# A change to a kernel

A Trainium2 kernel in Tile for eight cores. Each change is traced through the code before it is run; then its result is given, and at the end why.

## The inputs

From the reference program:

~~~python
D_MODEL = 1024
BATCH = 1
SEQ = 512
DEPTH = 1
HEAD_DIM = 64
D_MIX = D_MODEL
SWA_WIDTH = D_MIX // 2
MOBA_WIDTH = D_MIX - SWA_WIDTH
SWA_Q_HEADS = SWA_WIDTH // HEAD_DIM
SWA_KV_HEADS = 2
SWA_KV_WIDTH = SWA_KV_HEADS * HEAD_DIM
MOBA_HEADS = MOBA_WIDTH // HEAD_DIM
N_HEADS_TOTAL = SWA_Q_HEADS + MOBA_HEADS
WINDOW = 128
SWA_BLOCK = 128
MOBA_BLOCK = 256
MOBA_TOPK = 3
MOBA_QCHUNK = 32
NUM_BUCKETS = 32
MAX_DISTANCE = 1024
PLE_DIM = 256
RMS_EPS = 1e-6
IN_SPLITS = (SWA_WIDTH, SWA_KV_WIDTH, SWA_KV_WIDTH, SWA_WIDTH,
             MOBA_WIDTH, MOBA_WIDTH, MOBA_WIDTH, MOBA_WIDTH)
IN_COLS = sum(IN_SPLITS)
kernel_name = "hybrid_swa_sink_moba_t5bias_ple"
_drawn_inputs = setup_float32
def setup_float32(seed: int = 0) -> dict:
    key = jax.random.key(0)
    ks = jax.random.split(key, 12)
    f32 = jnp.float32
    return {
        "x": jax.random.normal(ks[0], (BATCH, SEQ, D_MODEL), f32),
        "p": jax.random.normal(ks[1], (DEPTH, BATCH, SEQ, PLE_DIM), f32),
        "norm_in": 1.0 + 0.02 * jax.random.normal(ks[2], (DEPTH, D_MODEL), f32),
        "w_in": jax.random.normal(ks[3], (DEPTH, D_MODEL, IN_COLS), f32) * D_MODEL ** -0.5,
        "sinks": 0.5 * jax.random.normal(ks[4], (DEPTH, SWA_Q_HEADS), f32),
        "rel_bias": 0.5 * jax.random.normal(ks[5], (NUM_BUCKETS, N_HEADS_TOTAL), f32),
        "w_out": jax.random.normal(ks[6], (DEPTH, D_MIX, D_MODEL), f32) * D_MIX ** -0.5,
        "ple_norm": 1.0 + 0.02 * jax.random.normal(ks[7], (DEPTH, D_MODEL), f32),
        "w_ple_gate": jax.random.normal(ks[8], (DEPTH, D_MODEL, D_MODEL), f32) * D_MODEL ** -0.5,
        "w_ple_proj": jax.random.normal(ks[9], (DEPTH, PLE_DIM, D_MODEL), f32) * (0.5 * PLE_DIM ** -0.5),
        "final_norm": 1.0 + 0.02 * jax.random.normal(ks[10], (D_MODEL,), f32),
    }
def setup_float32(seed=0):
    import zlib
    import numpy as np
    out = dict(_drawn_inputs(seed))
    spreads = {}
    factors = {'norm_in': 8.0,
     'sinks': 54.619,
     'ple_norm': 64.0,
     'final_norm': 8.539,
     'p': 7.411,
     'w_ple_gate': 8.0,
     'w_ple_proj': 7.444}
    for name, (base, spread) in spreads.items():
        noise = np.random.default_rng([zlib.crc32(name.encode()), seed]).standard_normal(out[name].shape)
        drawn = base * np.exp(spread * noise) if base else spread * noise
        out[name] = __import__('jax').numpy.asarray(drawn.astype(out[name].dtype))
    for name, factor in factors.items():
        out[name] = (out[name] * factor).astype(out[name].dtype)
    return out
def setup_inputs():
    return {k: jnp.asarray(v).astype(jnp.bfloat16) for k, v in setup_float32(0).items()}
~~~

## The kernel

This version passes the check below.

~~~python
import math
import numpy as np
import ml_dtypes
import concourse.bass as bass
import concourse.tile as tile
from concourse import mybir
from concourse.kernels.custom_comms.operand import get_peer_info
from concourse.libnrt import PhysicalAddress, logical_to_physical_core_id
F32 = mybir.dt.float32
BF = mybir.dt.bfloat16
F16 = mybir.dt.float16
F32R = mybir.dt.float32r
ALU = mybir.AluOpType
ACTF = mybir.ActivationFunctionType
AX = mybir.AxisListType
GROUPS = [list(range(8))]
NEG = -1.0e30
EPS = 1e-6
MS = 1.0 / 64.0
def input_shard_spec():
    return {}
def _bucket(d):
    n = max(int(d), 0)
    if n < 16:
        return n
    v = np.float32(np.log(np.float32(n) / np.float32(16))) / np.float32(math.log(1024 / 16)) * np.float32(16)
    return min(16 + int(v), 31)
def _onehots():
    oh = np.zeros((33, 1024), np.float32)
    for y in range(640):
        d = 511 - y
        if d >= 0:
            oh[_bucket(d), y] = 1.0
        else:
            oh[32, y] = NEG
    for y in range(384):
        d = 255 - y
        if 0 <= d < 128:
            oh[_bucket(d), 640 + y] = 1.0
        else:
            oh[32, 640 + y] = NEG
    return oh.astype(ml_dtypes.bfloat16)
def _consts():
    c = np.zeros((128, 256), np.float32)
    c[:, 0:128] = np.eye(128)
    c[:, 128:256] = np.eye(128)[::-1]
    return c.astype(ml_dtypes.bfloat16)
def kernel(tc, ins, outs):
    nc = tc.nc
    x = ins["x"][0]
    p = ins["p"][0][0]
    w_in = ins["w_in"][0]
    w_out = ins["w_out"][0]
    w_gate = ins["w_ple_gate"][0]
    w_proj = ins["w_ple_proj"][0]
    out = outs[0][0]
    oh_d = nc.inline_tensor(_onehots(), "bias_onehot")
    cst_d = nc.inline_tensor(_consts(), "const_mats")
    rv_d = nc.dram_tensor("rv_scratch", [1024], BF)
    engs = {mybir.EngineType.PE, mybir.EngineType.Activation, mybir.EngineType.DVE,
            mybir.EngineType.Pool, mybir.EngineType.SP}
    with (
        tc.sbuf_pool(name="sb", bufs=1) as sb,
        tc.sbuf_pool(name="att", bufs=2) as att,
        tc.psum_pool(name="ps", bufs=1) as ps,
        tc.manual_schedule(engines=engs),
    ):
        def bank(i, shape, dt, name):
            return ps.tile(shape, dt, name=name, tag="b%d" % i)
        def warm(b_, n_, w=512):
            w_ = bank(b_, [128, 512], F32, "wrm")
            for _ in range(n_):
                nc.tensor.matmul(w_[:, 0:w], zt[:, 0:128], zt[:, 0:w], start=True, stop=True)
        def hold(dma, after):
            tc.add_manual_dep(dma.ins, after.ins.name, mybir.DependencyInfo(mybir.DependencyClass.Sync, mybir.DependencyReason.DATA), reason="keep the DMA engines free for the exchange")
        tab = sb.tile([33, 16], BF, name="tab")
        nc.vector.memset(tab[:], 1.0)
        zt = sb.tile([128, 512], BF, name="zt")
        nc.vector.memset(zt[:], 0.0)
        tl = sb.tile([128, 1], F32, name="tl")
        nc.scalar.activation(tl[:], zt[:, 0:1], ACTF.Exp)
        nc.scalar.dma_start(out=tab[0:32, :], in_=ins["rel_bias"][:, :])
        oh = sb.tile([33, 1024], BF, name="oh")
        nc.scalar.dma_start(out=oh[:], in_=oh_d[:, :])
        gg = sb.tile([16, 128], BF, name="gg")
        nc.gpsimd.dma_start(out=gg[0:8, :], in_=ins["norm_in"][0].rearrange("(k p) -> k p", p=128))
        nc.gpsimd.dma_start(out=gg[8:16, :], in_=ins["ple_norm"][0].rearrange("(k p) -> k p", p=128))
        cst = sb.tile([128, 256], BF, name="cst")
        nc.sync.dma_start(out=cst[:], in_=cst_d[:, :])
        xs = sb.tile([128, 4, 1024], BF, name="xs")
        for t in range(4):
            nc.sync.dma_start(out=xs[:, t, :], in_=x[t * 128:(t + 1) * 128, :])
        pid = nc.sync.partition_id()
        warm(7, 6)
        ident = cst[:, 0:128]
        anti = cst[:, 128:256]
        pidg = nc.gpsimd.partition_id()
        tc2 = sb.tile([33, 2], BF, name="tc2")
        nc.gpsimd.tensor_copy(out=tc2[:].rearrange("p (s o) -> p s o", o=1),
                              in_=tab[:].rearrange("p (s h) -> p s h", s=2)[:, :, bass.ds(pidg, 1)])
        id32 = sb.tile([128, 128], F32, name="id32")
        nc.gpsimd.tensor_copy(out=id32[:], in_=ident)
        id16 = sb.tile([128, 128], F16, name="id16")
        nc.gpsimd.tensor_copy(out=id16[:], in_=ident)
        mhalf = sb.tile([128, 4], F32, name="mhalf")
        nc.gpsimd.memset(mhalf[:], -0.5)
        sel = sb.tile([4, 4, 128], F32R, name="sel")
        nc.gpsimd.tensor_copy(out=sel[:], in_=ident[0:4, 0:4].unsqueeze(2).broadcast_to([4, 4, 128]))
        idm = sb.tile([32, 32], BF, name="idm")
        nc.gpsimd.tensor_scalar(out=idm[:], in0=cst[0:32, 0:32], scalar1=MS, scalar2=None, op0=ALU.mult)
        sink = sb.tile([128, 8], BF, name="sink")
        nc.gpsimd.dma_start(out=sink[:], in_=ins["sinks"][0:1, :].broadcast_to([128, 8]))
        W = sb.tile([128, 8, 8, 64], BF, name="W")
        SEG = [(0, 1), (1280, 1), (512, 4), (1792, 1), (768, 1), (2816, 1), (640, 4), (2304, 1)]
        def load_w(s):
            o, dv = SEG[s]
            h = pid if dv == 1 else pid // 4
            nc.sync.dma_start(
                out=W[:, :, s, :],
                in_=w_in[:, o:o + 512 // dv].rearrange("(k p) c -> p k c", p=128)[:, :, bass.ds(h * 64, 64)],
            )
        TB = sb.tile([128, 512], BF, name="TB")
        TS = sb.tile([128, 257], BF, name="TS")
        rvc = sb.tile([128, 8], F32, name="rvc")
        rv = sb.tile([8, 128], BF, name="rv")
        wo = sb.tile([128, 8, 1024], BF, name="wo")
        wg = sb.tile([128, 8, 1024], BF, name="wg")
        wp = sb.tile([128, 2, 1024], BF, name="wp")
        xm = sb.tile([32, 2, 1024], BF, name="xm")
        pm = sb.tile([32, 2, 256], BF, name="pm")
        fn = sb.tile([128, 256], BF, name="fn")
        xg = sb.tile([128, 8, 512], F16, name="xg")
        ss = sb.tile([128, 5], F32, name="ss")
        sqj = sb.tile([128, 1024], BF, name="sqj")
        sqj2 = sb.tile([128, 1024], BF, name="sqj2")
        rm = sb.tile([128, 4], F32, name="rm")
        r1 = sb.tile([128, 4], F32, name="r1")
        rh = sb.tile([128, 4], F32, name="rh")
        rT = sb.tile([4, 128], F32R, name="rT")
        rbc = sb.tile([128, 512], F32, name="rbc")
        gf = sb.tile([128, 16], F32, name="gf")
        xt = [bank(k, [128, 2, 512], BF, "xt%d" % k) for k in range(4)]
        def xpose(t, ks=range(8)):
            for k in ks:
                nc.tensor.transpose(xt[k // 2][:, k % 2, t * 128:(t + 1) * 128], xs[:, t, k * 128:(k + 1) * 128], ident)
        def sq_act(t, c0, c1, o):
            nc.scalar.activation(sqj[:, c0:c1], xs[:, t, c0:c1], ACTF.Square, accum_out=ss[:, o:o + 1])
        def sq_dve(t, c0, c1, o):
            nc.vector.scalar_tensor_tensor(
                out=sqj2[:, c0:c1], in0=xs[:, t, c0:c1], scalar=1.0, in1=xs[:, t, c0:c1],
                op0=ALU.mult, op1=ALU.mult, accum_out=ss[:, o:o + 1])
        xpose(0)
        sq_act(0, 0, 1024, 0)
        sq_dve(1, 0, 1024, 1)
        xpose(1)
        rvp = bank(6, [128, 8], F32, "rvp")
        for j in range(8):
            h = 1 if j < 5 else 0
            nc.tensor.matmul(rvp[:, j:j + 1], oh[:, j * 128:(j + 1) * 128], tc2[:, h:h + 1], start=(j == 0), stop=True, skip_group_check=True)
        gps = bank(4, [128, 16], BF, "gps")
        nc.tensor.transpose(gps[:], gg[:], ident[0:16, 0:16])
        nc.vector.tensor_copy(out=rvc[:], in_=rvp[:])
        nc.vector.tensor_copy(out=gf[:], in_=gps[:])
        xpose(2, range(0, 5))
        rvt = bank(5, [8, 128], F32, "rvt")
        nc.tensor.transpose(rvt[:], rvc[:], id32[:])
        nc.vector.tensor_copy(out=rv[:], in_=rvt[:])
        xpose(2, range(5, 8))
        sq_act(2, 0, 1024, 2)
        xpose(3)
        sq_dve(3, 0, 512, 3)
        sq_act(3, 512, 1024, 4)
        warm(7, 3)
        for s in range(3):
            load_w(s)
        nc.sync.dma_start(out=rv_d[:].rearrange("(a b) -> a b", a=8), in_=rv[:])
        for s in range(3, 5):
            load_w(s)
        rva = rv_d[:]
        nc.sync.dma_start(out=TB[:], in_=bass.AP(rva.tensor, 0, [[1, 128], [1, 512]]))
        nc.sync.dma_start(out=TS[:, 0:256], in_=bass.AP(rva.tensor, 640, [[1, 128], [1, 256]]))
        for s in range(5, 8):
            load_w(s)
        for k in range(0, 8, 4):
            for h in range(2):
                nc.sync.dma_start(
                    out=wo[h * 64:(h + 1) * 64, k:k + 4],
                    in_=w_out[h * 512 + k * 64:h * 512 + (k + 4) * 64, :].rearrange("(s p) n -> p s n", p=64),
                )
        nc.sync.dma_start(out=xm[:], in_=x.rearrange("(c n) f -> n c f", c=2)[bass.ds(pid * 32, 32)])
        nc.sync.dma_start(out=pm[:], in_=p.rearrange("(c n) f -> n c f", c=2)[bass.ds(pid * 32, 32)])
        for q in range(4):
            nc.sync.dma_start(
                out=fn[q * 32:(q + 1) * 32, :],
                in_=ins["final_norm"][q * 256:(q + 1) * 256].unsqueeze(0).broadcast_to([32, 256]),
            )
        gates = []
        for k in range(8):
            gates.append(nc.sync.dma_start(out=wg[:, k, :], in_=w_gate[k * 128:(k + 1) * 128, :]))
        for k in range(2):
            nc.sync.dma_start(out=wp[:, k, :], in_=w_proj[k * 128:(k + 1) * 128, :])
        KO = [0, 2, 1, 3, 4, 6, 5, 7]
        for n_, k in enumerate(KO):
            src = xt[k // 2][:, k % 2, :]
            if k in (0, 1, 6):
                nc.scalar.activation(xg[:, k, :], src, ACTF.Copy, scale=gf[:, k:k + 1])
            else:
                nc.vector.tensor_scalar(out=xg[:, k, :], in0=src, scalar1=gf[:, k:k + 1], scalar2=None, op0=ALU.mult)
            if n_ == 1:
                nc.vector.tensor_tensor(out=ss[:, 3:4], in0=ss[:, 3:4], in1=ss[:, 4:5], op=ALU.add)
                nc.vector.tensor_scalar(out=rm[:], in0=ss[:, 0:4], scalar1=1.0 / 1024, scalar2=EPS, op0=ALU.mult, op1=ALU.add)
                nc.gpsimd.tensor_tensor(out=r1[:], in0=rm[:], in1=mhalf[:], op=ALU.pow)
                nc.gpsimd.tensor_copy(out=TS[:, 256:257], in_=sink[:, bass.ds(pidg, 1)])
        qT = sb.tile([128, 512], F16, name="qT")
        kT = sb.tile([128, 512], F16, name="kT")
        qps = bank(4, [128, 512], F32, "qps")
        kps = [bank(5, [128, 256], F32, "kps0"), bank(7, [128, 256], F32, "kps1")]
        for k in KO:
            nc.tensor.matmul(qps[:], W[:, k, 0:2, :].rearrange("p a b -> p (a b)"), xg[:, k, :], start=(k == KO[0]), stop=(k == KO[-1]))
            if k == KO[-2]:
                rtp = bank(6, [4, 128], F32, "rtp")
                nc.tensor.transpose(rtp[:], r1[:], id32[:])
                nc.vector.tensor_copy(out=rT[:], in_=rtp[:])
        rbp = bank(0, [128, 512], F32, "rbp")
        for t in range(4):
            nc.tensor.matmul(rbp[:, t * 128:(t + 1) * 128], sel[:, t, :], rT[:], start=True, stop=True)
        nc.scalar.copy(rbc[:], rbp[:])
        for c in range(2):
            for k in KO:
                nc.tensor.matmul(kps[c][:], W[:, k, 2:4, :].rearrange("p a b -> p (a b)"), xg[:, k, c * 256:(c + 1) * 256], start=(k == KO[0]), stop=(k == KO[-1]))
        nc.vector.tensor_scalar(out=rh[:], in0=r1[:], scalar1=0.5 * MS, scalar2=None, op0=ALU.mult)
        f1 = sb.tile([128, 32], F32, name="f1")
        fold = sb.tile([128, 4, 32], F32, name="fold")
        nc.vector.tensor_reduce(f1[:], ident.rearrange("p (b m) -> p m b", m=32), axis=AX.X, op=ALU.add)
        nc.gpsimd.tensor_copy(out=fold[:], in_=f1[:].unsqueeze(1).broadcast_to([128, 4, 32]))
        def evac_q(c):
            cs = slice(c * 256, (c + 1) * 256)
            nc.vector.scalar_tensor_tensor(out=qT[:, cs], in0=qps[:, cs], scalar=0.125, in1=rbc[:, cs], op0=ALU.mult, op1=ALU.mult)
        def evac_k(c):
            cs = slice(c * 256, (c + 1) * 256)
            nc.vector.tensor_tensor(out=kT[:, cs], in0=kps[c][:], in1=rbc[:, cs], op=ALU.mult)
        v = sb.tile([128, 4, 128], F16, name="v")
        g = sb.tile([128, 4, 128], F32, name="g")
        th = sb.tile([128, 4, 128], F32, name="th")
        sg = sb.tile([128, 4, 128], F32, name="sg")
        vgp = {}
        def proj(c, s, tl_=(0, 1)):
            if 0 in tl_:
                vgp[c, s] = bank(s // 2 - 2, [128, 2, 128], F32, "vg%d%d" % (c, s))
            for t in tl_:
                for k in range(8):
                    nc.tensor.matmul(
                        vgp[c, s][:, t, :], xg[:, k, (2 * c + t) * 128:(2 * c + t + 1) * 128],
                        W[:, k, s:s + 2, :].rearrange("p a b -> p (a b)"),
                        start=(k == 0 and t == 0), stop=(k == 7), skip_group_check=True,
                    )
        def half(c):
            return slice(2 * c, 2 * c + 2)
        def v_evac(c):
            nc.vector.tensor_tensor(out=v[:, half(c)], in0=vgp[c, 6][:], in1=rh[:, half(c)].unsqueeze(2).broadcast_to([128, 2, 128]), op=ALU.mult)
        def g_evac(c):
            nc.vector.tensor_tensor(out=g[:, half(c)], in0=vgp[c, 4][:], in1=r1[:, half(c)].unsqueeze(2).broadcast_to([128, 2, 128]), op=ALU.mult)
        def g_tanh(c):
            nc.scalar.activation(th[:, half(c)], g[:, half(c)], ACTF.Tanh, scale=0.5)
        def g_silu(c):
            nc.vector.scalar_tensor_tensor(out=sg[:, half(c)], in0=th[:, half(c)], scalar=1.0, in1=g[:, half(c)], op0=ALU.add, op1=ALU.mult)
        mixT = [sb.tile([128, 256], F16, name="mixT%d" % c) for c in range(2)]
        st = {}
        def lo_(i):
            return 0 if i else 128
        def scores(i):
            n = 128 * (i + 1)
            lo = lo_(i)
            Sa = bank(2 + 2 * (i % 2), [128, 257], F32, "Sa%d" % i)
            Sb = bank(3 + 2 * (i % 2), [128, 512], F32, "Sb%d" % i)
            nc.tensor.matmul(Sa[:, lo:257], anti, TS[:, lo:257], start=True, stop=False)
            nc.tensor.matmul(Sa[:, lo:256], qT[0:64, i * 128:(i + 1) * 128], kT[0:64, 128 * (i - 1) + lo:128 * (i + 1)], start=False, stop=True)
            nc.tensor.matmul(Sb[:, 0:n], anti, TB[:, 512 - n:512], start=True, stop=False)
            nc.tensor.matmul(Sb[:, 0:n], qT[64:128, i * 128:(i + 1) * 128], kT[64:128, 0:n], start=False, stop=True)
            st[i] = dict(Sa=Sa, Sb=Sb)
            st[i]["nm"] = att.tile([128, 2], F32, name="nm")
            st[i]["sums"] = att.tile([128, 2], F32, name="sums")
        def max_a(i):
            nc.vector.tensor_reduce(st[i]["nm"][:, 0:1], st[i]["Sa"][:, lo_(i):257], axis=AX.X, op=ALU.max, negate=True)
        def max_b(i):
            nc.vector.tensor_reduce(st[i]["nm"][:, 1:2], st[i]["Sb"][:, 0:128 * (i + 1)], axis=AX.X, op=ALU.max, negate=True)
        def exp_a(i):
            d, lo = st[i], lo_(i)
            d["Pa"] = att.tile([128, 257], F16, name="Pa")
            nc.scalar.activation(d["Pa"][:, lo:257], d["Sa"][:, lo:257], ACTF.Exp, bias=d["nm"][:, 0:1], accum_out=d["sums"][:, 0:1])
        def exp_b(i):
            d, n = st[i], 128 * (i + 1)
            d["Pb"] = att.tile([128, 512], F16, name="Pb")
            nc.scalar.activation(d["Pb"][:, 0:n], d["Sb"][:, 0:n], ACTF.Exp, bias=d["nm"][:, 1:2], accum_out=d["sums"][:, 1:2])
        def ptrans(i):
            d = st[i]
            j0 = 0 if i else 1
            PT = bank(6 + i % 2, [128, 6, 128], F16, "PT%d" % i)
            for j in range(j0, 2):
                nc.tensor.transpose(PT[:, j, :], d["Pa"][:, j * 128:(j + 1) * 128], id16[:])
            for j in range(i + 1):
                nc.tensor.transpose(PT[:, 2 + j, :], d["Pb"][:, j * 128:(j + 1) * 128], id16[:])
            d["PT"] = PT
        def pt_copy(i, act=False):
            d = st[i]
            j0, PT = (0 if i else 1), d["PT"]
            d["PTs"] = att.tile([128, 6, 128], F16, name="PTs")
            if act:
                nc.scalar.copy(d["PTs"][:, j0:3 + i, :], PT[:, j0:3 + i, :])
            else:
                nc.vector.tensor_copy(out=d["PTs"][:, j0:3 + i, :], in_=PT[:, j0:3 + i, :])
        def recip(i):
            d = st[i]
            d["rs"] = att.tile([128, 2], F32, name="rs")
            nc.vector.reciprocal(out=d["rs"][:], in_=d["sums"][:])
        def scale_gate(i):
            c = i // 2
            if i % 2 == 0:
                st["sgr", c] = att.tile([128, 4, 64], F32, name="sgr")
            h = 2 * (i % 2)
            nc.gpsimd.tensor_tensor(
                out=st["sgr", c][:, h:h + 2, :], in0=sg[:, i, :].rearrange("p (s d) -> p s d", s=2),
                in1=st[i]["rs"][:].unsqueeze(2).broadcast_to([128, 2, 64]), op=ALU.mult)
        def pv(i):
            d, c = st[i], i // 2
            PTs = d["PTs"]
            j0 = 0 if i else 1
            if i % 2 == 0:
                st["O", c] = bank(6, [128, 4, 64], F32, "O%d" % c)
            O = st["O", c]
            h = 2 * (i % 2)
            for j in range(j0, 2):
                nc.tensor.matmul(O[:, h, :], PTs[:, j, :], v[:, i - 1 + j, 0:64], start=(j == j0), stop=(j == 1), skip_group_check=True)
            for j in range(i + 1):
                nc.tensor.matmul(O[:, h + 1, :], PTs[:, 2 + j, :], v[:, j, 64:128], start=(j == 0), stop=(j == i), skip_group_check=True)
        def mix_(c):
            st["mix", c] = att.tile([128, 256], F16, name="mix")
            nc.vector.tensor_tensor(out=st["mix", c][:].rearrange("p (s d) -> p s d", s=4), in0=st["O", c][:], in1=st["sgr", c][:], op=ALU.mult)
        def mtrans(c):
            mT = bank(7, [128, 256], F16, "mT%d" % c)
            for i in range(2):
                nc.tensor.transpose(mT[:, i * 128:(i + 1) * 128], st["mix", c][:, i * 128:(i + 1) * 128], id16[:])
            st["last", c] = nc.vector.tensor_copy(out=mixT[c][:], in_=mT[:])
        mA = [sb.tile([128, 8, 32], F16, name="mA%d" % c) for c in range(2)]
        ev = [sb.tile([128, 8, 256], BF, name="ev%d" % c) for c in range(2)]
        yb = [sb.tile([128, 256], BF, name="yb%d" % c) for c in range(2)]
        pmT = sb.tile([128, 2, 2, 32], BF, name="pmT")
        s2 = {}
        def ple_t():
            pT2 = bank(2, [128, 2, 2, 32], BF, "pT2")
            for c in range(2):
                for k in range(2):
                    nc.tensor.transpose(pT2[:, c, k, :], pm[:, c, k * 128:(k + 1) * 128], ident[0:32, 0:32])
            nc.vector.tensor_copy(out=pmT[:], in_=pT2[:])
        def ple_mm(k):
            if k == 0:
                s2["pp"] = bank(2, [128, 2, 256], F32, "pp")
            for c in range(2):
                for q in range(4):
                    nc.tensor.matmul(s2["pp"][q * 32:(q + 1) * 32, c, :], pmT[:, c, k, :], wp[:, k, q * 256:(q + 1) * 256],
                                     start=(k == 0 and c == 0), stop=(k == 1), skip_group_check=True)
        def out_mm(c):
            px = bank(4 + c, [128, 256], F32, "px%d" % c)
            for q in range(4):
                nc.tensor.matmul(px[q * 32:(q + 1) * 32, :], idm[:], xm[:, c, q * 256:(q + 1) * 256], start=True, stop=False)
            for s in range(8):
                for q in range(4):
                    nc.tensor.matmul(px[q * 32:(q + 1) * 32, :], mA[c][:, s, :], wo[:, s, q * 256:(q + 1) * 256], start=False, stop=(s == 7))
            s2[c] = dict(px=px)
        def out_ev(c):
            px = s2[c]["px"]
            x1h = att.tile([128, 256], F16, name="x1h")
            nc.vector.tensor_copy(out=x1h[:], in_=px[:])
            sq2 = att.tile([128, 2], F32, name="sq2")
            junk = att.tile([128, 256], BF, name="junk")
            nc.scalar.activation(junk[:], x1h[:], ACTF.Square, accum_out=sq2[:, 0:1])
            s2[c].update(sq2=sq2, junk=junk, x1h=x1h)
        def norm(c):
            d = s2[c]
            x1p = bank(3, [128, 2, 128], F16, "x1p%d" % c)
            for j in range(2):
                nc.tensor.transpose(x1p[:, j, :], d["x1h"][:, j * 128:(j + 1) * 128], id16[:])
            d["x1T"] = att.tile([128, 2, 4, 32], F16, name="x1T")
            g2v = gf[:, 8:16].rearrange("p (q j) -> p j q", j=2).unsqueeze(3).broadcast_to([128, 2, 4, 32])
            nc.vector.tensor_tensor(out=d["x1T"][:], in0=x1p[:].rearrange("p j (q r) -> p j q r", q=4), in1=g2v, op=ALU.mult)
            fp = bank(c, [128, 1], F32, "fpa%d" % c)
            nc.tensor.matmul(fp[:], fold[:].rearrange("p a b -> p (a b)"), d["sq2"][:, 0:1], start=True, stop=True)
            rm2 = att.tile([128, 1], F32, name="rm2")
            nc.vector.tensor_scalar(out=rm2[:], in0=fp[:], scalar1=4.0 / 1024, scalar2=EPS / 1024, op0=ALU.mult, op1=ALU.add)
            d["r2"] = att.tile([128, 1], F32, name="r2")
            nc.gpsimd.tensor_tensor(out=d["r2"][:], in0=rm2[:], in1=mhalf[:, 0:1], op=ALU.pow)
        def gate(c, ks):
            d = s2[c]
            if ks[0] == 0:
                d["pg"] = bank(6 + c, [128, 256], F32, "pg%d" % c)
            for k in ks:
                for q in range(4):
                    nc.tensor.matmul(d["pg"][q * 32:(q + 1) * 32, :], d["x1T"][:, k % 2, k // 2, :], wg[:, k, q * 256:(q + 1) * 256], start=(k == 0), stop=(k == 7))
        def gate_tanh(c):
            d = s2[c]
            d["tg"] = att.tile([128, 256], F32, name="tg")
            nc.scalar.activation(d["tg"][:], d["pg"][:], ACTF.Tanh, scale=d["r2"][:])
        def fin_u(c):
            d = s2[c]
            d["u"] = att.tile([128, 256], F32, name="u")
            nc.vector.scalar_tensor_tensor(out=d["u"][:], in0=d["tg"][:], scalar=1.0, in1=s2["pp"][:, c, :], op0=ALU.add, op1=ALU.mult)
        def fin_y(c):
            d = s2[c]
            d["y"] = att.tile([128, 256], F32, name="y")
            nc.vector.scalar_tensor_tensor(out=d["y"][:], in0=d["u"][:], scalar=0.5 * MS, in1=d["px"][:], op0=ALU.mult, op1=ALU.add)
            nc.scalar.activation(d["junk"][:], d["y"][:], ACTF.Square, accum_out=d["sq2"][:, 1:2])
        def fin_r(c):
            d = s2[c]
            fq = bank(c, [128, 1], F32, "fpb%d" % c)
            nc.tensor.matmul(fq[:], fold[:].rearrange("p a b -> p (a b)"), d["sq2"][:, 1:2], start=True, stop=True)
            rm3 = att.tile([128, 1], F32, name="rm3")
            nc.vector.tensor_scalar(out=rm3[:], in0=fq[:], scalar1=4.0 / 4096, scalar2=EPS / 4096, op0=ALU.mult, op1=ALU.add)
            d["r3"] = att.tile([128, 1], F32, name="r3")
            nc.gpsimd.tensor_tensor(out=d["r3"][:], in0=rm3[:], in1=mhalf[:, 0:1], op=ALU.pow)
        def fin_o(c):
            d = s2[c]
            nc.vector.scalar_tensor_tensor(out=yb[c][:], in0=d["y"][:], scalar=d["r3"][:], in1=fn[:], op0=ALU.mult, op1=ALU.mult)
        def place(arm, r):
            lg = arm.logical - arm.logical % 8 + r
            return PhysicalAddress.from_phys(logical_to_physical_core_id(lg, arm.node_id_4), node_id=arm.node_id_4)
        def link(arm, r):
            return get_peer_info(place(arm, r), place(arm, 0))
        def to_root(arm, cc, c):
            r = arm.logical % 8
            to = link(arm, r)
            cc.remote_dma(ev[c][:, r, :], yb[c][:], remote_sem=cc.sems[2 + c], pid=to.peer_pid,
                          routing_id=to.peer_routing_id, dma_engine_mask=to.peer_dma_mask)
        ov = out.rearrange("(c r p) f -> c p r f", c=2, p=32)
        evac_q(0)
        evac_q(1)
        evac_k(0)
        scores(0)
        max_a(0)
        max_b(0)
        exp_a(0)
        exp_b(0)
        scores(1)
        max_a(1)
        max_b(1)
        exp_a(1)
        exp_b(1)
        evac_k(1)
        proj(0, 4)
        g_evac(0)
        g_tanh(0)
        proj(0, 6, (0,))
        ptrans(0)
        pt_copy(0)
        g_silu(0)
        recip(0)
        scale_gate(0)
        proj(0, 6, (1,))
        ptrans(1)
        pt_copy(1, act=True)
        recip(1)
        scale_gate(1)
        v_evac(0)
        scores(2)
        max_a(2)
        exp_a(2)
        pv(0)
        pv(1)
        mix_(0)
        max_b(2)
        exp_b(2)
        scores(3)
        max_a(3)
        exp_a(3)
        max_b(3)
        proj(1, 4)
        mtrans(0)
        hold(gates[2], st["last", 0])
        with tc.collective(replica_groups=GROUPS, shared_outs=[t[:] for t in mA + ev], sems=4) as cc:
            cc.remote_dma_broadcast_einops(mA[0][:], mixT[0][:], remote_sem=cc.sems[0], rearrange="R p (S t) -> S p R t")
            g_evac(1)
            proj(1, 6, (0,))
            ptrans(2)
            pt_copy(2)
            recip(2)
            exp_b(3)
            recip(3)
            g_tanh(1)
            g_silu(1)
            scale_gate(2)
            scale_gate(3)
            proj(1, 6, (1,))
            ptrans(3)
            v_evac(1)
            pt_copy(3)
            cc.wait_inc(cc.sems[0], 16, acquire=[mA[0][:]])
            out_mm(0)
            pv(2)
            pv(3)
            mix_(1)
            ple_t()
            mtrans(1)
            hold(gates[6], st["last", 1])
            cc.remote_dma_broadcast_einops(mA[1][:], mixT[1][:], remote_sem=cc.sems[1], rearrange="R p (S t) -> S p R t")
            out_ev(0)
            warm(0, 3)
            norm(0)
            warm(1, 3)
            cc.wait_inc(cc.sems[1], 16, acquire=[mA[1][:]])
            out_mm(1)
            out_ev(1)
            gate(0, range(8))
            gate_tanh(0)
            norm(1)
            ple_mm(0)
            gate(1, range(8))
            gate_tanh(1)
            ple_mm(1)
            fin_u(0)
            fin_y(0)
            fin_r(0)
            fin_u(1)
            fin_y(1)
            fin_o(0)
            for arm in tc.SwitchCoreId([mybir.EngineType.Pool], n=256):
                to_root(arm, cc, 0)
            fin_r(1)
            fin_o(1)
            for arm in tc.SwitchCoreId([mybir.EngineType.Pool, mybir.EngineType.SP, mybir.EngineType.Activation], n=256):
                to_root(arm, cc, 1)
                if arm.logical % 8 == 0:
                    for c in range(2):
                        cc.wait_inc(cc.sems[2 + c], sum(bin(link(arm, r).peer_dma_mask).count("1") for r in range(8)), acquire=[ev[c][:]])
                        for q in range(4):
                            eng = nc.sync if q % 2 == 0 else nc.scalar
                            eng.dma_start(out=ov[c][:, :, q * 256:(q + 1) * 256], in_=ev[c][q * 32:(q + 1) * 32])
~~~

## The check

Each version is built for the chip and then run in the instruction-level simulator with its race detector on. The run must end, and the outputs must be finite and agree with the reference within bounds. A version can fail by a data race, a semaphore race, a deadlock, NaN or inf, wrong values, a read of memory that it has not written, or a refusal by the build. The simulator fills memory that was never written with NaN and refuses most reads of bytes that still belong to an earlier tile. Tile gives a tile its slot at its first write; tiles of one tag take their slots in the order in which the code first writes them, while other ready work may be reordered; a deadlock over slots is found when the kernel is built.

## Change 1, to the kernel above

~~~diff
--- before.py
+++ after.py
@@ -81,15 +81,15 @@
         nc.scalar.activation(tl[:], zt[:, 0:1], ACTF.Exp)
         nc.scalar.dma_start(out=tab[0:32, :], in_=ins["rel_bias"][:, :])
         oh = sb.tile([33, 1024], BF, name="oh")
-        nc.scalar.dma_start(out=oh[:], in_=oh_d[:, :])
         gg = sb.tile([16, 128], BF, name="gg")
         nc.gpsimd.dma_start(out=gg[0:8, :], in_=ins["norm_in"][0].rearrange("(k p) -> k p", p=128))
         nc.gpsimd.dma_start(out=gg[8:16, :], in_=ins["ple_norm"][0].rearrange("(k p) -> k p", p=128))
         cst = sb.tile([128, 256], BF, name="cst")
-        nc.sync.dma_start(out=cst[:], in_=cst_d[:, :])
         xs = sb.tile([128, 4, 1024], BF, name="xs")
         for t in range(4):
             nc.sync.dma_start(out=xs[:, t, :], in_=x[t * 128:(t + 1) * 128, :])
+            if t == 0:
+                nc.sync.dma_start(out=cst[:], in_=cst_d[:, :])
         pid = nc.sync.partition_id()
         warm(7, 6)
         ident = cst[:, 0:128]
@@ -151,26 +151,25 @@
                 op0=ALU.mult, op1=ALU.mult, accum_out=ss[:, o:o + 1])
         xpose(0)
         sq_act(0, 0, 1024, 0)
+        nc.scalar.dma_start(out=oh[:], in_=oh_d[:, :])
         sq_dve(1, 0, 1024, 1)
         xpose(1)
+        gps = bank(4, [128, 16], BF, "gps")
+        nc.tensor.transpose(gps[:], gg[:], ident[0:16, 0:16])
+        nc.vector.tensor_copy(out=gf[:], in_=gps[:])
+        xpose(2)
+        sq_act(2, 0, 1024, 2)
+        xpose(3)
+        sq_dve(3, 0, 512, 3)
+        sq_act(3, 512, 1024, 4)
         rvp = bank(6, [128, 8], F32, "rvp")
         for j in range(8):
             h = 1 if j < 5 else 0
             nc.tensor.matmul(rvp[:, j:j + 1], oh[:, j * 128:(j + 1) * 128], tc2[:, h:h + 1], start=(j == 0), stop=True, skip_group_check=True)
-        gps = bank(4, [128, 16], BF, "gps")
-        nc.tensor.transpose(gps[:], gg[:], ident[0:16, 0:16])
         nc.vector.tensor_copy(out=rvc[:], in_=rvp[:])
-        nc.vector.tensor_copy(out=gf[:], in_=gps[:])
-        xpose(2, range(0, 5))
+        warm(7, 2)
         rvt = bank(5, [8, 128], F32, "rvt")
         nc.tensor.transpose(rvt[:], rvc[:], id32[:])
-        nc.vector.tensor_copy(out=rv[:], in_=rvt[:])
-        xpose(2, range(5, 8))
-        sq_act(2, 0, 1024, 2)
-        xpose(3)
-        sq_dve(3, 0, 512, 3)
-        sq_act(3, 512, 1024, 4)
-        warm(7, 3)
         for s in range(3):
             load_w(s)
         nc.sync.dma_start(out=rv_d[:].rearrange("(a b) -> a b", a=8), in_=rv[:])
@@ -187,13 +186,6 @@
                     out=wo[h * 64:(h + 1) * 64, k:k + 4],
                     in_=w_out[h * 512 + k * 64:h * 512 + (k + 4) * 64, :].rearrange("(s p) n -> p s n", p=64),
                 )
-        nc.sync.dma_start(out=xm[:], in_=x.rearrange("(c n) f -> n c f", c=2)[bass.ds(pid * 32, 32)])
-        nc.sync.dma_start(out=pm[:], in_=p.rearrange("(c n) f -> n c f", c=2)[bass.ds(pid * 32, 32)])
-        for q in range(4):
-            nc.sync.dma_start(
-                out=fn[q * 32:(q + 1) * 32, :],
-                in_=ins["final_norm"][q * 256:(q + 1) * 256].unsqueeze(0).broadcast_to([32, 256]),
-            )
         gates = []
         for k in range(8):
             gates.append(nc.sync.dma_start(out=wg[:, k, :], in_=w_gate[k * 128:(k + 1) * 128, :]))
@@ -206,6 +198,8 @@
                 nc.scalar.activation(xg[:, k, :], src, ACTF.Copy, scale=gf[:, k:k + 1])
             else:
                 nc.vector.tensor_scalar(out=xg[:, k, :], in0=src, scalar1=gf[:, k:k + 1], scalar2=None, op0=ALU.mult)
+            if n_ == 3:
+                nc.vector.tensor_copy(out=rv[:], in_=rvt[:])
             if n_ == 1:
                 nc.vector.tensor_tensor(out=ss[:, 3:4], in0=ss[:, 3:4], in1=ss[:, 4:5], op=ALU.add)
                 nc.vector.tensor_scalar(out=rm[:], in0=ss[:, 0:4], scalar1=1.0 / 1024, scalar2=EPS, op0=ALU.mult, op1=ALU.add)
@@ -220,18 +214,26 @@
             if k == KO[-2]:
                 rtp = bank(6, [4, 128], F32, "rtp")
                 nc.tensor.transpose(rtp[:], r1[:], id32[:])
-                nc.vector.tensor_copy(out=rT[:], in_=rtp[:])
+        nc.vector.tensor_copy(out=rT[:], in_=rtp[:])
         rbp = bank(0, [128, 512], F32, "rbp")
-        for t in range(4):
-            nc.tensor.matmul(rbp[:, t * 128:(t + 1) * 128], sel[:, t, :], rT[:], start=True, stop=True)
-        nc.scalar.copy(rbc[:], rbp[:])
         for c in range(2):
             for k in KO:
                 nc.tensor.matmul(kps[c][:], W[:, k, 2:4, :].rearrange("p a b -> p (a b)"), xg[:, k, c * 256:(c + 1) * 256], start=(k == KO[0]), stop=(k == KO[-1]))
+                if c == 0 and k == KO[3]:
+                    for t in range(4):
+                        nc.tensor.matmul(rbp[:, t * 128:(t + 1) * 128], sel[:, t, :], rT[:], start=True, stop=True)
+        nc.scalar.copy(rbc[:], rbp[:])
         nc.vector.tensor_scalar(out=rh[:], in0=r1[:], scalar1=0.5 * MS, scalar2=None, op0=ALU.mult)
         f1 = sb.tile([128, 32], F32, name="f1")
         fold = sb.tile([128, 4, 32], F32, name="fold")
         nc.vector.tensor_reduce(f1[:], ident.rearrange("p (b m) -> p m b", m=32), axis=AX.X, op=ALU.add)
+        nc.gpsimd.dma_start(out=xm[:], in_=x.rearrange("(c n) f -> n c f", c=2)[bass.ds(pidg * 32, 32)])
+        nc.gpsimd.dma_start(out=pm[:], in_=p.rearrange("(c n) f -> n c f", c=2)[bass.ds(pidg * 32, 32)])
+        for q in range(4):
+            nc.gpsimd.dma_start(
+                out=fn[q * 32:(q + 1) * 32, :],
+                in_=ins["final_norm"][q * 256:(q + 1) * 256].unsqueeze(0).broadcast_to([32, 256]),
+            )
         nc.gpsimd.tensor_copy(out=fold[:], in_=f1[:].unsqueeze(1).broadcast_to([128, 4, 32]))
         def evac_q(c):
             cs = slice(c * 256, (c + 1) * 256)
@@ -305,7 +307,10 @@
             d = st[i]
             j0, PT = (0 if i else 1), d["PT"]
             d["PTs"] = att.tile([128, 6, 128], F16, name="PTs")
-            if act:
+            if act == "split":
+                nc.scalar.copy(d["PTs"][:, 0:3, :], PT[:, 0:3, :])
+                nc.vector.tensor_copy(out=d["PTs"][:, 3:3 + i, :], in_=PT[:, 3:3 + i, :])
+            elif act:
                 nc.scalar.copy(d["PTs"][:, j0:3 + i, :], PT[:, j0:3 + i, :])
             else:
                 nc.vector.tensor_copy(out=d["PTs"][:, j0:3 + i, :], in_=PT[:, j0:3 + i, :])
@@ -473,52 +478,53 @@
         exp_a(3)
         max_b(3)
         proj(1, 4)
+        g_evac(1)
         mtrans(0)
-        hold(gates[2], st["last", 0])
         with tc.collective(replica_groups=GROUPS, shared_outs=[t[:] for t in mA + ev], sems=4) as cc:
             cc.remote_dma_broadcast_einops(mA[0][:], mixT[0][:], remote_sem=cc.sems[0], rearrange="R p (S t) -> S p R t")
-            g_evac(1)
             proj(1, 6, (0,))
             ptrans(2)
-            pt_copy(2)
             recip(2)
             exp_b(3)
-            recip(3)
             g_tanh(1)
             g_silu(1)
+            pt_copy(2)
+            recip(3)
             scale_gate(2)
             scale_gate(3)
             proj(1, 6, (1,))
             ptrans(3)
             v_evac(1)
-            pt_copy(3)
-            cc.wait_inc(cc.sems[0], 16, acquire=[mA[0][:]])
-            out_mm(0)
+            pt_copy(3, act="split")
             pv(2)
             pv(3)
             mix_(1)
             ple_t()
             mtrans(1)
-            hold(gates[6], st["last", 1])
+            hold(gates[7], st["last", 1])
             cc.remote_dma_broadcast_einops(mA[1][:], mixT[1][:], remote_sem=cc.sems[1], rearrange="R p (S t) -> S p R t")
+            cc.wait_inc(cc.sems[0], 16, acquire=[mA[0][:]])
+            out_mm(0)
             out_ev(0)
-            warm(0, 3)
+            warm(0, 2)
             norm(0)
-            warm(1, 3)
+            warm(1, 2)
             cc.wait_inc(cc.sems[1], 16, acquire=[mA[1][:]])
             out_mm(1)
             out_ev(1)
-            gate(0, range(8))
+            gate(0, range(4))
+            norm(1)
+            gate(0, range(4, 8))
             gate_tanh(0)
-            norm(1)
+            gate(1, range(4))
             ple_mm(0)
-            gate(1, range(8))
+            ple_mm(1)
+            gate(1, range(4, 8))
             gate_tanh(1)
-            ple_mm(1)
             fin_u(0)
             fin_y(0)
+            fin_u(1)
             fin_r(0)
-            fin_u(1)
             fin_y(1)
             fin_o(0)
             for arm in tc.SwitchCoreId([mybir.EngineType.Pool], n=256):
~~~

### Trace

1. The hunks in order.
 - Hunk 1: the `oh` load leaves the head of the scalar queue; the `cst` load goes behind the first `xs` load on sync.
 - Hunk 2: the `oh` load is issued after `sq_act(0, ...)`. `gps` (bank 4) moves up. `rvp` (bank 6), `rvc` and `rvt` (bank 5) move behind `xpose(3)`. `warm(7, 3)` becomes `warm(7, 2)`. The copy `rv` from `rvt` is removed here.
 - Hunk 3: the `xm`, `pm` and `fn` loads leave sync.
 - Hunk 4: `tensor_copy(out=rv[:], in_=rvt[:])` reappears inside the `KO` loop at `n_ == 3`.
 - Hunk 5: the `rT` copy comes after the q loop; the `rbp` matmuls (bank 0) go inside the k projection; `xm`, `pm` and `fn` load on gpsimd, `xm` and `pm` with `pidg`.
 - Hunk 6: `pt_copy` gains a "split" form.
 - Hunk 7: the tail is reordered, `hold(gates[2], ...)` is dropped, and `gates[6]` becomes `gates[7]`.

2. Hunk 1. Does any reader of `cst` come before its load in the code? `ident` and `anti` are views made after the loop over `t`. The first readers are the gpsimd instructions that fill `id32`, `id16`, `sel` and `idm`, then `xpose(0)`. All of them follow the load in code order, so Tile gives them a wait. `warm(7, 6)` reads only `zt`, which a memset filled.

3. Hunk 2, the `oh` load. Its only readers are the eight `rvp` matmuls, which now stand after `xpose(3)`. The load stands after `sq_act(0, 0, 1024, 0)`, so the write precedes the reads. `tc2` reads `tab`, whose memset and `rel_bias` load are unchanged. This place is closed by the order of those lines.

4. Hunk 2, the banks. `gps` in bank 4 is written by a transpose and read into `gf`, and the next bank 4 tile is `qps`. `rvp` in bank 6 is read into `rvc` before `rtp` takes bank 6. `warm(7, 2)` writes bank 7 before `kps1`. First-write order within each tag agrees with code order.

5. Hunks 2 and 4, the path of `rv`. After the change the lines run as follows.
 - `nc.tensor.transpose(rvt[:], rvc[:], id32[:])`
 - `for s in range(3): load_w(s)`
 - `nc.sync.dma_start(out=rv_d[:].rearrange("(a b) -> a b", a=8), in_=rv[:])`
 - `load_w(3)` and `load_w(4)`, then the `TB` and `TS` loads from `rv_d`, then `load_w(5)` to `load_w(7)`, `wo`, `wg`, `wp`
 - the `KO` loop: `n_ = 0` (k=0), `n_ = 1` (k=2), `n_ = 2` (k=1), `n_ = 3` (k=3), where `nc.vector.tensor_copy(out=rv[:], in_=rvt[:])` stands.

 Who writes `rv` before the DMA reads it? `rv = sb.tile([8, 128], BF, name="rv")` only names the tile. The copy that used to stand between the `rvt` transpose and the DMA is gone, and a search of the printed code shows no other write of `rv`. The sole writer now comes later in the code than the sole reader.

6. Could Tile still order the copy ahead of the DMA? Dependencies are recorded as each instruction is traced, from the tile's access history. When the DMA is traced, `rv` has no write in its history, so no read-after-write edge exists. When the copy is traced, the earlier read gives a write-after-read edge, which makes the copy wait for the DMA. The framework therefore enforces the wrong order. Engine timing cannot rescue it, and `tc.manual_schedule` over all five engines keeps the written order on each queue.

7. What would the DMA read? `rv` gets its slot at its first write, and at the DMA it has none. Either the builder or simulator refuses the read of a tile without written bytes, or the 2 KiB source is NaN-filled memory. Were NaN let through, `rv_d` would carry it into all of `TB` and into `TS[:, 0:256]`, and then into every score matmul with `anti`. The earliest event is still the read itself. This is the finding: a read of `rv` before anything has written it.

8. Hunk 5. `rtp` is transposed at `k == KO[-2]`, that is k=5, and the copy to `rT` follows the q loop. The `rbp` matmuls come at c=0 after `KO[3]`, later than the copy. Bank 0 held `xt[0]`, which `xg` for k=0 and k=1 has already read. `rbc` is copied before `evac_q(0)`. Nothing is read early here.

9. Hunks 3 and 5, the moved loads. `pidg` exists before them. `pm` is first read in `ple_t`, `xm` in `out_mm(0)` and `fn` in `fin_o(0)`, all later in the code. The source slices equal the old ones with `pidg` in place of `pid`, and the loads neither cast nor transpose, so the gpsimd queue may carry them.

10. Hunk 7, the hold. `gates[7]` waits for `st["last", 1]`, and sync runs in order, so `wp` waits too. Does `mtrans(1)` depend on anything behind that point? It needs `mix_(1)`, `pv(2)`, `pv(3)` and, earlier on the tensor queue, `ple_t`, which reads `pm`. `pm` is now on gpsimd, ahead of the exchange. `out_mm(0)` is written after `mtrans(1)`, and its `wo` and `xm` do not sit behind the hold. No cycle forms.

11. Hunks 6 and 7, split copy and tail. With i=3, ScalarE takes `PT[:, 0:3, :]` and VectorE takes `PT[:, 3:6, :]`, covering all six blocks. Both read bank 7, and the Trainium skill's PSUM page counts two engines reading one bank and quadrant together as a collision. Tile serialises same-bank accesses of two engines within a tensor, so they are ordered. In the tail, `norm(1)` follows `out_ev(1)`, `ple_mm(0)` and `ple_mm(1)` precede `fin_u(0)`, and `fin_r(0)` follows `fin_y(0)`. Banks 0, 1, 3, 6 and 7 are taken over after their last readers. The waits on `cc.sems[0]` and `cc.sems[1]` keep the value 16.

12. Weighing. One fault is found, and it is certain on every schedule: the `rv_d` store reads `rv` ahead of its only write. It sits early in the kernel, before scores or exchange. NaN in the scores would be only a consequence, and a stall at build over the slotless tile is the lesser alternative. The forecast is a read of never-written memory.

Verdict before the run: it reads memory that it has not written, or goes out of bounds (chance of passing: 3 in 100).

### Result

The version read memory that it had not written, or went out of bounds.

~~~text
concourse.bass_interp.WorkerFailure: Worker process crashed during simulation: 1 (exit code 1), 2 (exit code 1), 3 (exit code 1), 4 (exit code 1), 5 (exit code 1), 6 (exit code 1), 7 (exit code 1), 8 (exit code 1)
Worker 1 raised RuntimeError: Attempt to read data for sbuf tensor rv_152 (id: 24) accessed memory that's uninitialized
(The other workers' errors are in this exception's `raised`, and on stderr.)
~~~

## Trying a fix

Step 5 found this fault: the message's sbuf tensor rv_152 is the tile `rv`, uninitialized when the `rv_d` store reads it on all eight workers. Its only write, at `n_ == 3`, must precede that store in code. Moving the `rv_d`, `TB` and `TS` lines behind the held `gates[7]` would close a cycle.

~~~diff
--- before.py
+++ after.py
@@ -171,4 +171,5 @@
         rvt = bank(5, [8, 128], F32, "rvt")
         nc.tensor.transpose(rvt[:], rvc[:], id32[:])
+        nc.vector.tensor_copy(out=rv[:], in_=rvt[:])
         for s in range(3):
             load_w(s)
@@ -199,6 +200,4 @@
             else:
                 nc.vector.tensor_scalar(out=xg[:, k, :], in0=src, scalar1=gf[:, k:k + 1], scalar2=None, op0=ALU.mult)
-            if n_ == 3:
-                nc.vector.tensor_copy(out=rv[:], in_=rvt[:])
             if n_ == 1:
                 nc.vector.tensor_tensor(out=ss[:, 3:4], in0=ss[:, 3:4], in1=ss[:, 4:5], op=ALU.add)
~~~

The copy again follows the `rvt` transpose and precedes the `rv_d` store, so the store gets a read-after-write wait. VectorE then waits for `rvt` before the `xg` work, but the transpose needs only `rvc` and `id32`, so no cycle arises. No tile or count is added. What remains is a second fault hidden by the early stop, in the moved gpsimd loads, the split copy or the exchange tail; none is visible in the code. Chance of passing: 88 in 100.

The patched version passed the check.

The run confirms that with the copy back behind the `rvt` transpose the store reads written bytes, and no second fault showed; the patched version was not run on a chip. The patch cures the fault and gives up the copy's place behind four `xg` writes. "On all eight workers" goes beyond the message: it prints the error of Worker 1 alone and lists the other seven as crashed.

## Why change 1 failed

The deciding rule comes from the tile's access history and the check: Tile makes a read wait only for writes already traced, and the simulator refuses a DMA store's read of SBUF bytes never written, as the message shows. Before the change, the copy stood between the `rvt` transpose and the store, so the store on the sync queue waited for it. A chip would go wrong too (not run): the store would send whatever lay in those SBUF bytes to `rv_d`, and `TB` and `TS[:, 0:256]` would carry it into the scores as bias.

The trace in hindsight. The forecast was right. Steps 5 and 6 decided it, and both hold. The 2 KiB in step 7 recounts as 8 × 128 × 2 bytes. Step 7 left open whether the build or the simulator would object, or NaN would spread; the message settles that the simulator refused the read. Steps 2 to 4 and 8 to 11 closed other moved lines, though not all, and the patched version, which keeps the moved lines, agrees in simulation only.

To carry over. When a write is moved later in the code, find every reader of its destination, DMA stores on other queues included, and check that each one that needs the written bytes still comes after the write in code order. From the tile's access history, Tile orders a read behind a write only if that write is already traced.
